# A change to a kernel

A Trainium2 kernel in raw Bass. Each change is traced through the code before it is run; then its result is given, and at the end why.

## The inputs

From the reference program:

~~~python
D_MODEL = 1024
BATCH = 1
SEQ = 256
DEPTH = 1
A_HEADS = 8
A_HEAD_DIM = 64
A_WIDTH = A_HEADS * A_HEAD_DIM
MOBA_BLOCK = 256
MOBA_TOPK = 3
MOBA_Q_CHUNK = 32
REL_BUCKETS = 32
REL_MAX_DIST = 128
B_HEADS = 8
B_HEAD_DIM = 64
B_WIDTH = B_HEADS * B_HEAD_DIM
DECAY_LORA = 64
AAA_LORA = 64
GATE_LORA = 160
GN_EPS = 64e-5
COL_A = 3 * A_WIDTH
COL_B = 3 * B_WIDTH + DECAY_LORA + AAA_LORA + GATE_LORA
COL_G = 2 * D_MODEL
TOTAL_IN = COL_A + COL_B + COL_G
PEER_HEADS = 8
PEER_NKEYS = 128
PEER_EXPERTS = PEER_NKEYS * PEER_NKEYS
PEER_TOPK = 16
PEER_QDIM = 256
PEER_HALF = PEER_QDIM // 2
PEER_CHUNK = 128
RMS_EPS = 1e-6
NEG = -1e30
kernel_name = 'moba_rwkv7_peer_hybrid'
_drawn_inputs = setup_inputs
def setup_inputs(seed: int = 0) -> dict:
    key = jax.random.key(seed)
    ks = jax.random.split(key, 26)
    f32 = jnp.float32
    L = DEPTH
    def nrm(k, shape, scale):
        return jax.random.normal(k, shape, f32) * scale
    ratio = jnp.arange(B_WIDTH, dtype=f32) / (B_WIDTH - 1)
    return {
        'x': nrm(ks[0], (BATCH, SEQ, D_MODEL), 1.0),
        'norm1_g': 1.0 + nrm(ks[1], (L, D_MODEL), 0.02),
        'w_in': nrm(ks[2], (L, D_MODEL, TOTAL_IN), D_MODEL ** -0.5),
        'rwkv_mu': jax.random.uniform(ks[3], (L, COL_B), f32),
        'w0': (-6.5 + 5.0 * ratio ** 0.85)[None, :] + nrm(ks[4], (L, B_WIDTH), 0.1),
        'w_lora_up': nrm(ks[5], (L, DECAY_LORA, B_WIDTH), 0.1),
        'a0': nrm(ks[6], (L, B_WIDTH), 0.1),
        'a_lora_up': nrm(ks[7], (L, AAA_LORA, B_WIDTH), AAA_LORA ** -0.5),
        'g_lora_up': nrm(ks[8], (L, GATE_LORA, B_WIDTH), GATE_LORA ** -0.5),
        'k_k': 0.85 + nrm(ks[9], (L, B_WIDTH), 0.05),
        'k_a': 1.0 + nrm(ks[10], (L, B_WIDTH), 0.05),
        'r_k': nrm(ks[11], (L, B_HEADS, B_HEAD_DIM), 0.1),
        'lnx_g': 1.0 + nrm(ks[12], (L, B_WIDTH), 0.02),
        'lnx_b': nrm(ks[13], (L, B_WIDTH), 0.02),
        'w_proj_a': nrm(ks[14], (L, A_WIDTH, D_MODEL), A_WIDTH ** -0.5),
        'w_proj_b': nrm(ks[15], (L, B_WIDTH, D_MODEL), B_WIDTH ** -0.5),
        'w_out': nrm(ks[16], (L, D_MODEL, D_MODEL), D_MODEL ** -0.5),
        'norm2_g': 1.0 + nrm(ks[17], (L, D_MODEL), 0.02),
        'peer_wq': nrm(ks[18], (L, D_MODEL, PEER_HEADS * PEER_QDIM), D_MODEL ** -0.5),
        'peer_subkeys': nrm(ks[19], (L, PEER_HEADS, 2, PEER_NKEYS, PEER_HALF), PEER_HALF ** -0.5),
        'peer_u': nrm(ks[20], (L, PEER_EXPERTS, D_MODEL), D_MODEL ** -0.5),
        'peer_v': nrm(ks[21], (L, PEER_EXPERTS, D_MODEL), 0.5),
        'rel_bias': nrm(ks[22], (A_HEADS, REL_BUCKETS), 0.5),
        'normf_g': 1.0 + nrm(ks[23], (D_MODEL,), 0.02),
    }
def setup_inputs(seed=0):
    import zlib
    import numpy as np
    out = dict(_drawn_inputs(seed))
    spreads = {}
    factors = {'lnx_g': 2.976, 'lnx_b': 2.873, 'normf_g': 2.902}
    for name, (base, spread) in spreads.items():
        noise = np.random.default_rng([zlib.crc32(name.encode()), seed]).standard_normal(out[name].shape)
        drawn = base * np.exp(spread * noise) if base else spread * noise
        out[name] = jnp.asarray(drawn.astype(out[name].dtype))
    for name, factor in factors.items():
        out[name] = (out[name] * factor).astype(out[name].dtype)
    return out
~~~

## The kernel

This version passes the check below. Parts that the changes do not touch are left out, as marked.

~~~python
import math
from contextlib import ExitStack
import concourse.bass as bass
from concourse import mybir
F32 = mybir.dt.float32
F32R = mybir.dt.float32r
BF16 = mybir.dt.bfloat16
U32 = mybir.dt.uint32
ALU = mybir.AluOpType
ACT = mybir.ActivationFunctionType
AX_X = mybir.AxisListType.X
P = 128
T = 256
NT = T // P
D = 1024
KT = D // P
HEADS = 8
HD = 64
W = HEADS * HD
CT = W // P
LORA = 64
GLORA = 160
NB_R = 16
NB_IN = 28
NB_GATE = 16
NKEYS = 128
TOPK = 16
RMS_EPS = 1e-6
GN_EPS = 64e-5
NEG = -1e30
LOWEST = -3.0e38
RAW = 4
HALF = NKEYS // 2
PICKS_AT = 12
V_N1, V_N2 = 0, 8
V_W0, V_A0, V_KK, V_KA, V_RK, V_LG, V_LB = 16, 20, 24, 28, 32, 36, 40
V_MU = 44
NMIX = 15
NVEC = V_MU + NMIX
C_ID, C_ONE, C_BLK, C_IOTA, C_M4, C_NM1, C_NM1T, C_LV = 0, 128, 256, 384, 512, 1024, 1152, 1280
LEVELS = [2, 4, 8, 16, 32, 64]
NCONST = C_LV + 128 * len(LEVELS)
def block_program(nc, x, w_in, w_proj, w_out, w_q, u_t, v_t, vecs, gain_row, lora_wa, lora_g, rel_bias_t, bucket_onehot,
                  consts, subkeys_t, out):
    with ExitStack() as ctx:
        def sb(name, shape, dt=F32):
            return ctx.enter_context(nc.sbuf_tensor(name, shape, dt))
        def sem(name):
            return ctx.enter_context(nc.semaphore(name))
        arena_at = -(-nc.sbuf_base // 32) * 32
        arena = sb("arena", [P, P * T])
        xT = sb("xT", [P, KT, T])
        xh = sb("xh", [P, KT, T], F32R)
        xl = sb("xl", [P, KT, T], F32R)
# ... lines 55 to 59 left out
        vec = sb("vec", [P, NVEC])
# ... lines 61 to 65 left out
        gt = sb("gt", [P, T])
        small = sb("small", [P, 96])
        rms = small[:, 56:60]
        kk_scale, gn_scale = small[:, 64:80], small[:, 80:96]
        PS = ctx.enter_context(nc.psum_tensor("PS", [P, 8, 512], F32))
        bias_dram = nc.dram_tensor("bias_rows", [HEADS, 512], F32, kind="Internal").ap()
        ident = con[:, C_ID:C_ID + P]
        ones = con[:, C_ONE:C_ONE + P]
# ... lines 74 to 80 left out
        def area(a, n, *shape):
            v = arena[:, a:a + n]
            if len(shape) == 2:
                return v.rearrange("p (a b) -> p a b", b=shape[1])
            if len(shape) == 3:
                return v.rearrange("p (a b c) -> p a b c", b=shape[1], c=shape[2])
            return v
        gates = area(0, 4096, 16, T)
        oh = nc.alloc_sbuf_tensor_at("oh", [P, KT, T], F32R, offset=arena_at + 4 * 4096)
        ol = nc.alloc_sbuf_tensor_at("ol", [P, KT, T], F32R, offset=arena_at + 4 * 6144)
# ... lines 91 to 93 left out
        sq = area(R0 + 10240, 2048, KT, T)
        xn = area(R0 + 15360, 2048, KT, T)
        q0, k0, v0 = NB_R, NB_R + CT, NB_R + 2 * CT
# ... lines 97 to 107 left out
        def slot(n):
            return area(R0 + 1024 * n, 1024, CT, T)
        gB, bonus, bh, kh, vtok = slot(0), slot(1), slot(4), slot(5), area(R0 + 6144, 1024, NT, W)
        KR = area(R0 + 2048, 2048, CT, 2, T)
# ... lines 112 to 115 left out
        E = area(R0 + 12288, CT * 2 * 129, CT, 2, 129)
# ... lines 117 to 120 left out
        X = area(R0 + 16384, 2048, 16, P)
        XT = area(R0 + 18432, 2048, 16, P)
# ... lines 123 to 125 left out
        ST = area(R0 + 24064, 256, CT, HD)
# ... lines 127 to 129 left out
        qT = area(16384, 4096, 16, T)
        subk = area(20480, 2048, 16, P)
        S = area(22528, 4096, 2, 16, P)
# ... lines 133 to 144 left out
        def query_reversed(a):
            return a.rearrange("p (n t) -> p n t", t=P)[:, :, ::-1]
        def bcast4(a):
            return con[:, a:a + P].unsqueeze(1).to_broadcast([P, 4, P])
        landed = [sem(f"unit_landed{j}") for j in range(RAW)]
        hi_made = sem("hi_made")
        lo_dve = sem("lo_made_by_vector")
        lo_pool = sem("lo_made_by_gpsimd")
        unit_done = sem("unit_multiplied")
        act_evac = sem("act_evacuated")
        dve_evac = sem("dve_evacuated")
# ... lines 156 to 161 left out
        sq_made, ss_made, rms_ps, scaled = sem("sq_made"), sem("ss_made"), sem("rms_spread"), sem("scaled")
        xh_made, xl_dve, xl_pool = sem("xh_made"), sem("xl_made_by_vector"), sem("xl_made_by_gpsimd")
        inv_made, root_made = sem("inverse_made"), sem("root_made")
# ... lines 165 to 180 left out
        p1_ps, p1_sb, x_ps, x_sb = sem("p1_ps"), sem("p1_sb"), sem("x_ps"), sem("x_sb")
        g_ps, g_sb, sk_ps, sk_sb, st_ps, st_sb = (sem("g_ps"), sem("g_sb"), sem("sk_ps"), sem("sk_sb"), sem("st_ps"),
                                                  sem("st_sb"))
        o_ps, o_sb, mu_ps, cen_sb, var_ps, ob_made = (sem("o_ps"), sem("o_sb"), sem("mu_ps"), sem("cen_sb"),
                                                      sem("var_ps"), sem("ob_made"))
        y_made, h_made = sem("y_made"), sem("h_made")
        subk_in, score_ps, score_sb = sem("subk_in"), sem("score_ps"), sem("score_sb")
        shift_made, exp_made, picks_made, picks_ps, picks_sb = (sem("shift_made"), sem("exp_made"), sem("picks_made"),
                                                                sem("picks_ps"), sem("picks_sb"))
        hot_made = sem("hot_made")
        hot_ps = sem("gates_made")
        gates_used = sem("gates_used")
        coef_made = sem("coef_made")
# ... lines 194 to 197 left out
        U_PROJ = NB_IN + NB_GATE
        U_OUT = U_PROJ + KT
        U_Q = U_OUT + KT
        U_U = U_Q + 2 * HEADS
        U_V = U_U + NKEYS
        block = ctx.enter_context(nc.Block())
        @block.sync
        def _(sp):
            def load(src, j):
                sp.dma_start(raw[:, j, :], src).then_inc(landed[j], 16)
            sp.dma_start(con[:, 0:C_M4], consts[:, 0:C_M4]).then_inc(const_in, 16)
            for n in range(NT):
                sp.dma_start(xin[:, n, :], x[P * n:P * n + P, :]).then_inc(x_in, 16)
            sp.dma_start(vec[:], vecs).then_inc(const_in, 16)
            for j in range(RAW):
                load(w_in[j], j)
# ... lines 214 to 246 left out
            with sp.Fori(1, 4) as i:
                for j in range(RAW):
                    sp.wait_ge(unit_done, 4 * i + (U_Q + j - 3))
                    load(w_q[4 * i + j], j)
            for j in range(RAW):
                sp.wait_ge(unit_done, U_U + j - 3)
                load(u_t[j], j)
            with sp.Fori(1, 32) as i:
                for j in range(RAW):
                    sp.wait_ge(unit_done, 4 * i + (U_U + j - 3))
                    load(u_t[4 * i + j], j)
            for j in range(RAW):
                sp.wait_ge(unit_done, U_V + j - 3)
                load(v_t[j], j)
            sp.wait_ge(coef_made, HALF + 2)
            sp.dma_start(gain_all, gain_row.to_broadcast([P, D])).then_inc(gain_in, 16)
            with sp.Fori(1, 32) as i:
                for j in range(RAW):
                    sp.wait_ge(unit_done, 4 * i + (U_V + j - 3))
                    load(v_t[4 * i + j], j)
            for n in range(4):
                sp.wait_ge(fin_sb, n + 1)
                sp.dma_start(out.rearrange("(n p) d -> n p d", p=P)[n // 2, :, 512 * (n % 2):512 * (n % 2) + 512],
                             result[:, n // 2, 512 * (n % 2):512 * (n % 2) + 512]).then_inc(stored, 16)
            sp.wait_ge(stored, 64)
        @block.tensor
        def _(pe):
            mm = nc.tensor.matmul
            LO_DVE_SKIP = U_OUT + 4 - NB_R
            def splits_ready(g, lo_sem, lo_count):
                pe.wait_ge(hi_made, g + 1)
                pe.wait_ge(lo_sem, lo_count)
            def product(ps, s, mh, ml, k0=0, k1=KT, tile_ready=None):
                for k in range(k0, k1):
                    if tile_ready:
                        tile_ready(k)
                    c = slice(P * k, P * k + P)
                    mm(ps, hi[:, s, c], mh[:, k, :], start=(k == k0), stop=False)
                    mm(ps, hi[:, s, c], ml[:, k, :], start=False, stop=False)
                    last = mm(ps, lo[:, s, c], mh[:, k, :], start=False, stop=(k == k1 - 1))
                return last
            def spread_rms(n):
                pe.wait_ge(root_made, n + 1)
                for t in range(NT):
                    last = mm(PS[:, 2, P * t:P * t + P], rms[:, t:t + 1].to_broadcast([P, P]), ident, start=True,
                              stop=True)
                last.then_inc(rms_ps, 1)
            def low_part_made(n):
                def wait(k):
                    if k < XL_POOL:
                        pe.wait_ge(xl_pool, XL_POOL * n + k + 1)
                    else:
                        pe.wait_ge(xl_dve, (KT - XL_POOL) * n + k - XL_POOL + 1)
                return wait
            pe.sem_inc(act_evac, 2)
            pe.sem_inc(hot_ps, 2)
            pe.wait_ge(x_in, 32)
            pe.wait_ge(const_in, 32)
            for b in range(4):
                for c in range(4):
                    k, n = 2 * b + c // 2, c % 2
                    last = nc.tensor.transpose(PS[:, 4 + b, P * c:P * c + P], xin[:, n, P * k:P * k + P], ident)
                last.then_inc(xt_ps, 1)
            spread_rms(0)
            def first_unit(i, j, tile_ready=None):
                splits_ready(4 * i + j, lo_dve, 4 * i + (j + 1))
                pe.wait_ge(act_evac, 4 * i + (j + 1))
                product(PS[:, j % 2, 0:T], j, xh, xl, tile_ready=tile_ready).then_inc(unit_done, 1)
            first_unit(0, 0, low_part_made(0))
            pe.wait_ge(lora_in, 80)
# ... lines 317 to 323 left out
            def in_unit(i, j):
                splits_ready(4 * i + j, lo_pool, 4 * i + (j + 1 - NB_R))
                pe.wait_ge(act_evac, 4 * i + (j + 1))
                product(PS[:, j % 2, 0:T], j, xh, xl).then_inc(unit_done, 1)
            def units(*gs):
                for g in gs:
                    in_unit(g // 4, g % 4)
# ... lines 331 to 344 left out
            def head_sums(bank, src):
                for n in range(NT):
                    for c in range(CT):
                        a = 8 * n + 2 * c
                        last = mm(PS[:, bank, a:a + 2], src[:, c, P * n:P * n + P], head_cols, start=True, stop=True)
                return last
            def spread_heads(bank, scale):
                for c in range(CT):
                    for n in range(NT):
                        a = 8 * n + 2 * c
                        b = T * (c % 2) + P * n
                        last = mm(PS[:, bank + c // 2, b:b + P], scale[:, HD * a:HD * a + P], ident, start=True,
                                  stop=True)
                return last
# ... lines 359 to 504 left out
            pe.wait_ge(gn_wide, 1)
            spread_heads(5, osb_flat).then_inc(gn_ps, 1)
            units(43)
            evacs = U_PROJ
            pe.wait_ge(act_evac, 2 + evacs)
            for g in range(U_PROJ, U_OUT):
                splits_ready(g, lo_pool, g + 1 - NB_R)
                if g >= U_PROJ + 2:
                    pe.wait_ge(dve_evac, g - U_PROJ - 1)
                product(PS[:, g % 2, 0:T], g % 4, oh, ol, 0, 4)
                pe.wait_ge(ob_made, 1)
                product(PS[:, g % 2, T:2 * T], g % 4, oh, ol, 4, 8).then_inc(unit_done, 1)
            def sum_squares(k):
                pe.wait_ge(sq_made, k + 1)
                for t in range(NT):
                    last = mm(PS[:, 2 + t, 0:1], sq[:, k, P * t:P * t + P], ones[:, 0:1], start=(k == 0),
                              stop=(k == KT - 1))
                return last
            for g in range(U_OUT, U_Q):
                splits_ready(g, *((lo_pool, g + 1 - NB_R) if g < U_OUT + 4 else (lo_dve, g + 1 - LO_DVE_SKIP)))
                if g >= U_OUT + 2:
                    pe.wait_ge(h_made, g - U_OUT - 1)
                else:
                    pe.wait_ge(dve_evac, g - U_PROJ - 1)
                product(PS[:, g % 2, 0:T], g % 4, xh, xl,
                        tile_ready=(lambda k: pe.wait_ge(y_made, k + 1)) if g == U_OUT else None
                        ).then_inc(unit_done, 1)
                if g >= U_OUT + 2:
                    sum_squares(g - U_OUT - 2)
            sum_squares(KT - 2)
            sum_squares(KT - 1).then_inc(ss_made, 1)
            spread_rms(1)
            def query_unit(i, j, tile_ready=None):
                splits_ready(4 * i + (U_Q + j), lo_dve, 4 * i + (U_Q + j + 1 - LO_DVE_SKIP))
                pe.wait_ge(act_evac, 4 * i + (U_PROJ + j + 1))
                product(PS[:, j % 2, 0:T], j, xh, xl, tile_ready=tile_ready).then_inc(unit_done, 1)
            for j in range(4):
                query_unit(0, j, None if j else low_part_made(1))
            with pe.Fori(1, 4) as i:
                for j in range(4):
                    query_unit(i, j)
            evacs += U_U - U_Q
            pe.wait_ge(act_evac, evacs + 2)
            pe.wait_ge(subk_in, 16)
            for m in range(8):
                n, q = m // 4, m % 4
                if m >= 4:
                    pe.wait_ge(score_sb, m - 3)
                for u in range(4 * q, 4 * q + 4):
                    last = mm(PS[:, 4 + m % 4, P * (u % 4):P * (u % 4) + P], qT[:, u, P * n:P * n + P], subk[:, u, :],
                              start=True, stop=True)
                last.then_inc(score_ps, 1)
            def expert_unit(i, j):
                splits_ready(4 * i + (U_U + j), lo_pool, 4 * i + (U_OUT + 4 - NB_R + j + 1))
                product(PS[:, U_BANKS[j], 0:T], j, xh, xl).then_inc(unit_done, 1)
            def gated_unit(i, j):
                n = 4 * i + (j - HALF)
                expert_unit(i, j)
                pe.wait_ge(hot_made, n + 1)
                pe.wait_ge(gates_used, n + 1)
                for k in range(4):
                    last = mm(PS[:, 2 + j % 2, P * k:P * k + P], oh1[:, j % 2, k, :], oh2[:, j % 2, k, :],
                              start=True, stop=True)
                last.then_inc(hot_ps, 1)
            pe.wait_ge(score_sb, 8)
            for j in range(4):
                expert_unit(0, j)
            with pe.Fori(1, PICKS_AT + 1) as i:
                for j in range(4):
                    pe.wait_ge(act_evac, 4 * i + (evacs + 2 + j - 3))
                    expert_unit(i, j)
            pe.wait_ge(picks_made, 1)
# ... lines 577 to 580 left out
            with pe.Fori(PICKS_AT + 1, HALF // 4) as i:
                for j in range(4):
                    pe.wait_ge(act_evac, 4 * i + (evacs + 2 + j - 3))
                    expert_unit(i, j)
            pe.wait_ge(picks_sb, 3)
            for j in range(4):
                pe.wait_ge(act_evac, evacs + 2 + HALF + j - 3)
                gated_unit(HALF // 4, j)
            with pe.Fori(HALF // 4 + 1, NKEYS // 4) as i:
# ... lines 590 to 592 left out
            evacs += NKEYS
            pe.wait_ge(act_evac, evacs + 2)
            pe.wait_ge(gates_used, HALF + 2)
            pe.wait_ge(zero_made, 1)
# ... lines 597 to 602 left out
            with pe.Fori(0, NKEYS // 4) as i:
                for j in range(4):
# ... lines 605 to 607 left out
                    for b in range(4):
# ... lines 609 to 613 left out
                        last = mm(o, gh[:, j, t], lo[:, j, c], start=False, stop=False, skip_group_check=True)
                    last.then_inc(unit_done, 1)
            for b in range(4):
                mm(PS[:, b, :], zeros[:, 0:P], zeros, start=False, stop=True,
                   skip_group_check=True).then_inc(acc_done, 1)
        @block.scalar
        def _(act):
            def make_hi(G, j):
                act.wait_ge(landed[j], 16 * G + 16)
                nc.scalar.copy(hi[:, j, :], raw[:, j, :]).then_inc(hi_made, 1)
            def next_hi(G, j):
                make_hi(G if j < 2 else G + 1, (j + 2) % 4)
            def rms_root(n):
                act.wait_ge(inv_made, n + 1)
                nc.scalar.activation(rms[:, 0:2], rms[:, 0:2], ACT.Sqrt).then_inc(root_made, 1)
            def operand_high(n):
                for k in range(KT):
                    act.wait_ge(scaled, KT * n + k + 1)
                    nc.scalar.copy(xh[:, k, :], xn[:, k, :]).then_inc(xh_made, 1)
            nc.scalar.preload_act_table(ACT.Sqrt)
            act.wait_ge(x_in, 32)
            for n in range(NT):
                nc.scalar.activation(sq.rearrange("p a b -> p (a b)")[:, D * n:D * n + D], xin[:, n, :], ACT.Square,
                                     accum_out=rms[:, n:n + 1]).then_inc(ss_made, 1)
            make_hi(0, 0)
            rms_root(0)
            operand_high(0)
            make_hi(0, 1)
            def in_evac(i, j):
                next_hi(i, j)
                act.wait_ge(unit_done, 4 * i + (j + 1))
                nc.scalar.copy(pT[:, 4 * i + j, :], PS[:, j % 2, 0:T]).then_inc(act_evac, 1)
            def gate_evac(*gs):
                for g in gs:
                    next_hi(g // 4, g % 4)
                    act.wait_ge(unit_done, g + 1)
                    nc.scalar.activation(gates[:, (g - NB_IN - 4) % NB_GATE, :], PS[:, g % 2, 0:T],
                                         ACT.Sigmoid).then_inc(act_evac, 1)
            in_evac(0, 0)
            act.wait_ge(rows_ps, 1)
            nc.scalar.copy(rowsb[0:HEADS, :], PS[0:HEADS, 3, :]).then_inc(rows_sb, 1)
            for j in range(1, 4):
                in_evac(0, j)
# ... lines 657 to 693 left out
            for n in range(NT):
                act.wait_ge(vA_ps, n + 1)
                nc.scalar.copy(vtokA[:, n, :], PS[:, 4 + n, :]).then_inc(vA_sb, 1)
            gate_evac(28, 29, 30, 31)
            for n, dst in enumerate((vtok[:, 0, :], vtok[:, 1, :], tokk, tokb)):
                act.wait_ge(tok_ps, n + 1)
                nc.scalar.copy(dst, PS[:, (6, 7, 2, 3)[n], :]).then_inc(tok_sb, 1)
            act.wait_ge(sc_max, 2)
            for h in range(HEADS):
# ... lines 703 to 705 left out
            for h in range(HEADS):
                act.wait_ge(pt_ps, h + 1)
                nc.scalar.copy(PT01[:, h, :], PS[:, h % 4, 0:T]).then_inc(pt_sb, 1)
                nc.scalar.copy(PT2[:, h, :], PS[:, h % 4, T:T + P]).then_inc(pt_sb, 1)
            gate_evac(32, 33, 34)
            for n in range(4 * len(LEVELS) - 4):
                act.wait_ge(flip_ps, n + 1)
                q = n % 4
                nc.scalar.copy(XT[:, 4 * q:4 * q + 4, :].rearrange("p a b -> p (a b)"), PS[:, q, :]).then_inc(flip_sb, 1)
            gate_evac(*range(35, 42))
            act.wait_ge(gn_inv, 1)
            nc.scalar.activation(gn_scale, gn_scale, ACT.Sqrt).then_inc(gn_root, 1)
            gate_evac(42, 43)
            for g in range(U_PROJ, U_Q):
                next_hi(g // 4, g % 4)
            nc.scalar.preload_act_table(ACT.Sqrt)
            rms_root(1)
            operand_high(1)
            with act.Fori(0, 4) as i:
                for j in range(4):
                    next_hi(i + U_Q // 4, j)
                    act.wait_ge(unit_done, 4 * i + (U_Q + j + 1))
                    nc.scalar.copy(qT[:, 4 * i + j, :], PS[:, j % 2, 0:T]).then_inc(act_evac, 1)
            for m in range(8):
                act.wait_ge(score_ps, m + 1)
                nc.scalar.copy(S[:, m // 4, 4 * (m % 4):4 * (m % 4) + 4, :].rearrange("p a b -> p (a b)"),
                               PS[:, 4 + m % 4, :]).then_inc(score_sb, 1)
            nc.scalar.preload_act_table(ACT.Gelu)
            with act.Fori(0, PICKS_AT) as i:
                for j in range(4):
                    next_hi(i + U_U // 4, j)
                    act.wait_ge(unit_done, 4 * i + (U_U + j + 1))
                    nc.scalar.activation(coef[:, 4 * i + j, :], PS[:, U_BANKS[j], 0:T], ACT.Gelu).then_inc(act_evac, 1)
            act.wait_ge(shift_made, 2)
            nc.scalar.activation(bvs, bvs, ACT.Exp).then_inc(exp_made, 1)
            nc.scalar.preload_act_table(ACT.Gelu)
            with act.Fori(PICKS_AT, HALF // 4) as i:
                for j in range(4):
                    next_hi(i + U_U // 4, j)
                    act.wait_ge(unit_done, 4 * i + (U_U + j + 1))
                    nc.scalar.activation(coef[:, 4 * i + j, :], PS[:, U_BANKS[j], 0:T], ACT.Gelu).then_inc(act_evac, 1)
            with act.Fori(HALF // 4, NKEYS // 4) as i:
                for j in range(4):
                    next_hi(i + U_U // 4, j)
                    act.wait_ge(unit_done, 4 * i + (U_U + j + 1))
                    h = PS[:, U_BANKS[j], 0:T]
                    nc.scalar.activation(h, h, ACT.Gelu).then_inc(act_evac, 1)
            def make_gh(i, j):
                act.wait_ge(unit_done, 4 * i + (U_V + j - 3))
                nc.scalar.copy(gh[:, j % 4, :], coef[:, 4 * i + j, :]).then_inc(gh_made, 1)
            act.wait_ge(coef_made, HALF + 2)
            make_gh(0, 0)
# ... lines 758 to 776 left out
        def _(pool):
            def make_lo(i, j):
                pool.wait_ge(hi_made, 4 * i + (j + 1))
                nc.gpsimd.tensor_tensor(lo[:, j, :], raw[:, j, :], hi[:, j, :].bitcast(F32),
                                        ALU.subtract).then_inc(lo_pool, 1)
            def operand_low(n):
                for k in range(XL_POOL):
                    pool.wait_ge(xh_made, KT * n + k + 1)
                    nc.gpsimd.tensor_tensor(xl[:, k, :], xn[:, k, :], xh[:, k, :].bitcast(F32),
                                            ALU.subtract).then_inc(xl_pool, 1)
            operand_low(0)
            with pool.Fori(NB_R // 4, NB_IN // 4 + 1) as i:
                for j in range(4):
                    make_lo(i, j)
            pool.wait_ge(mask_in, 16)
            for q in range(2):
                pool.wait_ge(mat_sb, 4 * q + 4)
                nc.gpsimd.tensor_tensor(XT[:, 4 * q:4 * q + 4, :], mats[:, 4 * q:4 * q + 4, 2, :], bcast4(C_NM1T),
                                        ALU.mult).then_inc(xt_masked, 1)
                pool.wait_ge(xt_masked, q + 1)
                nc.gpsimd.tensor_tensor(XT[:, 4 * q:4 * q + 4, :], XT[:, 4 * q:4 * q + 4, :], bcast4(C_ID),
                                        ALU.add).then_inc(xt_made, 1)
            with pool.Fori(NB_IN // 4 + 1, U_OUT // 4 + 1) as i:
                for j in range(4):
                    make_lo(i, j)
            operand_low(1)
            with pool.Fori(0, NKEYS // 4) as i:
                for j in range(4):
                    make_lo(i + U_U // 4, j)
        @block.vector
        def _(dve):
            steps = [0]
            def link(ins):
                steps[0] += 1
                ins.then_inc(dve_step, 1)
                dve.wait_ge(dve_step, steps[0])
            V = nc.vector
            def make_lo(g, j):
                dve.wait_ge(hi_made, g)
                V.tensor_tensor(lo[:, j, :], raw[:, j, :], hi[:, j, :].bitcast(F32),
                                ALU.subtract).then_inc(lo_dve, 1)
            def per_channel(a):
                return vec[:, a:a + 1]
            def rms_inverse(dst, src, inv):
                link(V.tensor_scalar(dst, src, 1.0 / D, RMS_EPS, ALU.mult, ALU.add))
                V.reciprocal(dst, dst).then_inc(inv, 1)
            def rms_scale(n, gain):
                dve.wait_ge(rms_ps, n + 1)
                for k in range(KT):
                    V.scalar_tensor_tensor(out=xn[:, k, :], in0=xT[:, k, :], scalar=per_channel(gain + k),
                                           in1=PS[:, 2, 0:T], op0=ALU.mult, op1=ALU.mult).then_inc(scaled, 1)
                for k in range(XL_POOL, KT):
                    dve.wait_ge(xh_made, KT * n + k + 1)
                    V.tensor_tensor(xl[:, k, :], xn[:, k, :], xh[:, k, :].bitcast(F32), ALU.subtract).then_inc(xl_dve, 1)
            V.memset(relb[0:64, :], NEG).then_inc(dve_step, 1)
            steps[0] += 1
            for b in range(4):
                dve.wait_ge(xt_ps, b + 1)
                V.tensor_copy(xT[:, 2 * b:2 * b + 2, :], PS[:, 4 + b, :].rearrange("p (a b) -> p a b", a=2)
                              ).then_inc(xt_sb, 1)
            dve.wait_ge(ss_made, NT)
            rms_inverse(rms[:, 0:2], rms[:, 0:2], inv_made)
            make_lo(1, 0)
            dve.wait_ge(xt_sb, 4)
            rms_scale(0, V_N1)
            for j in range(1, 4):
                make_lo(j + 1, j)
            with dve.Fori(1, NB_R // 4) as i:
                for j in range(4):
                    make_lo(4 * i + (j + 1), j)
            dve.wait_ge(act_evac, 2 + NB_R)
            m15 = pT[:, 0:NMIX, :]
            V.tensor_tensor(mix[:, :, 1:T], m15[:, :, 0:T - 1], m15[:, :, 1:T], ALU.subtract)
# ... lines 850 to 854 left out
            def split_out(dst0, src):
                link(V.tensor_copy(oh[:, dst0[0]:dst0[1], :], src))
                return V.tensor_tensor(ol[:, dst0[0]:dst0[1], :], src, oh[:, dst0[0]:dst0[1], :].bitcast(F32),
                                       ALU.subtract)
# ... lines 859 to 927 left out
            def bank4(b):
                return PS[:, b, :].rearrange("p (a b) -> p a b", a=4)
# ... lines 930 to 992 left out
            V.tensor_copy(osb_flat.rearrange("p (a b) -> p a b", b=HD),
                          gn_scale.unsqueeze(2).to_broadcast([P, 16, HD])).then_inc(gn_wide, 1)
            dve.wait_ge(gn_ps, 1)
            for b in range(2):
                last = V.tensor_tensor(ocen[:, 2 * b:2 * b + 2, :], ocen[:, 2 * b:2 * b + 2, :],
                                       PS[:, 5 + b, :].rearrange("p (a b) -> p a b", a=2), ALU.mult)
            link(last)
            link(V.tensor_tensor(ocen, ocen, bonus, ALU.add))
            split_out((4, 8), ocen).then_inc(ob_made, 1)
            ya, yb = xn[:, 0, :], xn[:, 1, :]
            dve.wait_ge(act_evac, 2 + U_PROJ)
            for g in range(U_PROJ, U_OUT):
                k = g - U_PROJ
                dve.wait_ge(unit_done, g + 1)
                V.tensor_tensor(ya, PS[:, g % 2, 0:T], gates[:, k, :], ALU.mult)
                last = V.tensor_tensor(yb, PS[:, g % 2, T:2 * T], gates[:, KT + k, :], ALU.mult)
                last.then_inc(dve_evac, 1)
                dve.wait_ge(dve_evac, k + 1)
                link(V.tensor_tensor(ya, ya, yb, ALU.add))
                link(V.tensor_copy(xh[:, k, :], ya))
                V.tensor_tensor(xl[:, k, :], ya, xh[:, k, :].bitcast(F32), ALU.subtract).then_inc(y_made, 1)
                dve.wait_ge(y_made, k + 1)
            for g in range(U_OUT, U_Q):
                if g >= U_OUT + 2:
                    make_lo(g + 3, (g + 2) % 4)
                k = g - U_OUT
                dve.wait_ge(unit_done, g + 1)
                V.tensor_tensor(xT[:, k, :], xT[:, k, :], PS[:, g % 2, 0:T], ALU.add).then_inc(h_made, 1)
                dve.wait_ge(h_made, k + 1)
                V.tensor_tensor(sq[:, k, :], xT[:, k, :], xT[:, k, :], ALU.mult).then_inc(sq_made, 1)
            dve.wait_ge(ss_made, NT + 1)
            rms_inverse(rms[:, 0:2].unsqueeze(2), PS[:, 2:4, 0:1], inv_made)
            rms_scale(1, V_N2)
            for j in (2, 3):
                make_lo(U_Q + j + 1, j)
            with dve.Fori(1, 4) as i:
                for j in range(4):
                    make_lo(4 * i + (U_Q + j + 1), j)
            for n in range(NT):
                dve.wait_ge(score_sb, 8)
                def top16(values, vals, idx):
                    N = len(values)
                    for u in range(N):
                        last = V.max(vals[u][:, 0:8], values[u])
                    link(last)
                    for u in range(N):
                        last = V.max_index(idx[u][:, 0:8], vals[u][:, 0:8], values[u])
                    link(last)
                    for u in range(N):
                        last = V.match_replace(values[u], vals[u][:, 0:8], values[u], LOWEST)
                    link(last)
                    for u in range(N):
                        last = V.max(vals[u][:, 8:16], values[u])
                    link(last)
                    for u in range(N):
                        last = V.max_index(idx[u][:, 8:16], vals[u][:, 8:16], values[u])
                    link(last)
# ... lines 1050 to 1091 left out
            def one_hots(i, j):
                dve.wait_ge(hot_ps, 4 * i + (j + 1))
                for k in range(4):
                    t = 16 * i + (4 * j + k)
                    V.tensor_scalar(oh1[:, j % 2, k, :], iota_ps, i1T[:, bass.ds(t, 1)], gT[:, bass.ds(t, 1)],
                                    ALU.is_equal, ALU.mult)
                V.tensor_tensor(oh2[:, j % 2], iota_ps.unsqueeze(1).to_broadcast([P, 4, P]),
                                i2T[:, bass.ds(16 * i + 4 * j, 4)].unsqueeze(2).to_broadcast([P, 4, P]),
                                ALU.is_equal).then_inc(hot_made, 1)
            def coefficients(i, j):
                n = 4 * i + j
                dve.wait_ge(hot_ps, n + 3)
                dve.wait_ge(coef_made, n + 2)
                c = coef[:, :, bass.ds(4 * n, 4)]
                V.tensor_tensor(c, PS[:, 2 + j % 2, :].rearrange("p (t k) -> p k t", t=4), c,
                                ALU.mult).then_inc(gates_used, 1)
                dve.wait_ge(act_evac, n + (2 + U_PROJ + 16 + HALF + 1))
                dve.wait_ge(gates_used, n + 3)
                c = coef[:, n + HALF, :]
                V.tensor_tensor(c, PS[:, U_BANKS[j], 0:T], c, ALU.mult).then_inc(coef_made, 1)
# ... lines 1112 to 1125 left out
            with dve.Fori(0, NKEYS // 4) as i:
                for j in range(4):
                    dve.wait_ge(gh_made, 4 * i + (j + 1))
                    V.tensor_tensor(gl[:, j, :], coef[:, 4 * i + j, :], gh[:, j, :].bitcast(F32),
                                    ALU.subtract).then_inc(gl_made, 1)
                    make_lo(4 * i + (U_V + j + 1), j)
            dve.wait_ge(gain_in, 16)
# ... lines 1133 to 1140 left out
                h = slice(512 * (b % 2), 512 * (b % 2) + 512)
                V.scalar_tensor_tensor(out=result[:, b // 2, h], in0=PS[:, b, :], scalar=rms[:, b // 2 * 2:b // 2 * 2 + 1],
                                       in1=gain_all[:, h], op0=ALU.mult, op1=ALU.mult).then_inc(fin_sb, 1)
XL_POOL = 5
S_BANKS = [6, 7, 2, 3]
U_BANKS = [0, 1, 4, 5]
REL_ROW = 1
BIAS_OUT, BIAS_IN = 5, 8
def chunk_head(m):
    return m // 8, HD * (m % 8 // 4), m % 4
def shape_constants(np):
    r = np.arange(P)
    c = np.zeros((P, NCONST), np.float32)
# ... lines 1154 to 1160 left out
    def lower_left(n):
        t, s = r[:, None], r[None, :]
        return (t // (2 * n) == s // (2 * n)) & (t // n % 2 == 1) & (s // n % 2 == 0)
# ... lines 1164 to 1179 left out
def kernel(**inputs):
# ... lines 1181 to 1185 left out
    def units(w):
        n = w.shape[1] // P
        return _np.ascontiguousarray(w.reshape(KT, P, n, P).transpose(2, 1, 0, 3)).reshape(n, P, D)
    def cols(a):
        return a.reshape(-1, P).T
# ... lines 1191 to 1222 left out
    for name, a in arrays.items():
        a = _np.ascontiguousarray(a)
        sent[f"in_{name}"] = a
        args.append(nc.dram_tensor(f"in_{name}", a.shape, _mybir.dt.from_np(a.dtype), kind="ExternalInput").ap())
    args.append(nc.dram_tensor("out_0", (T, D), F32, kind="ExternalOutput").ap())
# ... lines 1228 to 1231 left out
~~~

## The check

Each version is built for the chip and then run in the instruction-level simulator with its race detector on. The run must end, and the outputs must be finite and agree with the reference within bounds. A version can fail by a data race, a semaphore race, a deadlock, NaN or inf, wrong values, a read of memory that it has not written, or a refusal by the build. The simulator fills memory that was never written with NaN and refuses most reads of bytes that still belong to an earlier tile. The race detector takes semaphore waits and drains, with what follows from them, as order. Queue order serves between TensorE's matmuls and transposes, except in the row-tile case below; on another engine it does not order a compute instruction's write after an earlier compute instruction's read, whatever the distance. It also counts as data races, when nothing orders them, two engines on one PSUM bank and 32-partition quadrant, reads included; two matmuls from different row tiles of one tiling mode into one bank and quadrant; and two Pool instructions in which different Q7 cores both read or both write the same 16 partitions, the cores being counted from each operand's start partition. A wait on an engine's compute instruction covers its earlier compute instructions. Most reads of SBUF or PSUM bytes last written under another tensor's name are refused, padding included.

## Change 1, to the kernel above

~~~diff
--- before.py
+++ after.py
@@ -184,6 +184,9 @@
         o_ps, o_sb, mu_ps, cen_sb, var_ps, ob_made = (sem("o_ps"), sem("o_sb"), sem("mu_ps"), sem("cen_sb"),
                                                       sem("var_ps"), sem("ob_made"))
         y_made, h_made = sem("y_made"), sem("h_made")
+        ysum_made, yh_made = sem("gated_sum_made"), sem("y_high_made")
+        qh_made, ql_made, h_kept, sums_made = (sem("query_high_made"), sem("query_low_made"), sem("h_kept"),
+                                               sem("square_sums_made"))
         subk_in, score_ps, score_sb = sem("subk_in"), sem("score_ps"), sem("score_sb")
         shift_made, exp_made, picks_made, picks_ps, picks_sb = (sem("shift_made"), sem("exp_made"), sem("picks_made"),
                                                                 sem("picks_ps"), sem("picks_sb"))
@@ -272,7 +275,7 @@
         @block.tensor
         def _(pe):
             mm = nc.tensor.matmul
-            LO_DVE_SKIP = U_OUT + 4 - NB_R
+            LO_DVE_SKIP = U_Q - NB_R
             def splits_ready(g, lo_sem, lo_count):
                 pe.wait_ge(hi_made, g + 1)
                 pe.wait_ge(lo_sem, lo_count)
@@ -285,10 +288,10 @@
                     mm(ps, hi[:, s, c], ml[:, k, :], start=False, stop=False)
                     last = mm(ps, lo[:, s, c], mh[:, k, :], start=False, stop=(k == k1 - 1))
                 return last
-            def spread_rms(n):
+            def spread_rms(n, bank):
                 pe.wait_ge(root_made, n + 1)
                 for t in range(NT):
-                    last = mm(PS[:, 2, P * t:P * t + P], rms[:, t:t + 1].to_broadcast([P, P]), ident, start=True,
+                    last = mm(PS[:, bank, P * t:P * t + P], rms[:, t:t + 1].to_broadcast([P, P]), ident, start=True,
                               stop=True)
                 last.then_inc(rms_ps, 1)
             def low_part_made(n):
@@ -307,7 +310,7 @@
                     k, n = 2 * b + c // 2, c % 2
                     last = nc.tensor.transpose(PS[:, 4 + b, P * c:P * c + P], xin[:, n, P * k:P * k + P], ident)
                 last.then_inc(xt_ps, 1)
-            spread_rms(0)
+            spread_rms(0, 2)
             def first_unit(i, j, tile_ready=None):
                 splits_ready(4 * i + j, lo_dve, 4 * i + (j + 1))
                 pe.wait_ge(act_evac, 4 * i + (j + 1))
@@ -508,39 +511,40 @@
             evacs = U_PROJ
             pe.wait_ge(act_evac, 2 + evacs)
             for g in range(U_PROJ, U_OUT):
+                k = g - U_PROJ
                 splits_ready(g, lo_pool, g + 1 - NB_R)
-                if g >= U_PROJ + 2:
-                    pe.wait_ge(dve_evac, g - U_PROJ - 1)
-                product(PS[:, g % 2, 0:T], g % 4, oh, ol, 0, 4)
-                pe.wait_ge(ob_made, 1)
-                product(PS[:, g % 2, T:2 * T], g % 4, oh, ol, 4, 8).then_inc(unit_done, 1)
-            def sum_squares(k):
-                pe.wait_ge(sq_made, k + 1)
-                for t in range(NT):
-                    last = mm(PS[:, 2 + t, 0:1], sq[:, k, P * t:P * t + P], ones[:, 0:1], start=(k == 0),
-                              stop=(k == KT - 1))
-                return last
+                if k >= 3:
+                    pe.wait_ge(y_made, k - 2)
+                product(PS[:, PROJ_BANKS[k % 3], 0:T], g % 4, oh, ol, 0, 4)
+                if k == 0:
+                    pe.wait_ge(ob_made, 1)
+                product(PS[:, PROJ_BANKS[k % 3], T:2 * T], g % 4, oh, ol, 4, 8).then_inc(unit_done, 1)
             for g in range(U_OUT, U_Q):
-                splits_ready(g, *((lo_pool, g + 1 - NB_R) if g < U_OUT + 4 else (lo_dve, g + 1 - LO_DVE_SKIP)))
-                if g >= U_OUT + 2:
-                    pe.wait_ge(h_made, g - U_OUT - 1)
-                else:
-                    pe.wait_ge(dve_evac, g - U_PROJ - 1)
-                product(PS[:, g % 2, 0:T], g % 4, xh, xl,
-                        tile_ready=(lambda k: pe.wait_ge(y_made, k + 1)) if g == U_OUT else None
-                        ).then_inc(unit_done, 1)
-                if g >= U_OUT + 2:
-                    sum_squares(g - U_OUT - 2)
-            sum_squares(KT - 2)
-            sum_squares(KT - 1).then_inc(ss_made, 1)
-            spread_rms(1)
+                k = g - U_OUT
+                splits_ready(g, lo_pool, g + 1 - NB_R)
+                if k >= 4:
+                    pe.wait_ge(ql_made, k - 3)
+                    pe.wait_ge(sq_made, k - 3)
+                    pe.wait_ge(h_kept, k - 3)
+                product(PS[:, OUT_BANKS[k % 4], 0:T], g % 4, xh, xl,
+                        tile_ready=(lambda k: pe.wait_ge(y_made, k + 1)) if k == 0 else None).then_inc(unit_done, 1)
             def query_unit(i, j, tile_ready=None):
                 splits_ready(4 * i + (U_Q + j), lo_dve, 4 * i + (U_Q + j + 1 - LO_DVE_SKIP))
                 pe.wait_ge(act_evac, 4 * i + (U_PROJ + j + 1))
-                product(PS[:, j % 2, 0:T], j, xh, xl, tile_ready=tile_ready).then_inc(unit_done, 1)
-            for j in range(4):
-                query_unit(0, j, None if j else low_part_made(1))
-            with pe.Fori(1, 4) as i:
+                product(PS[:, j % 2, 0:T], j, oh, ol, tile_ready=tile_ready).then_inc(unit_done, 1)
+            query_unit(0, 0, lambda k: pe.wait_ge(ql_made, k + 1))
+            query_unit(0, 1)
+            query_unit(0, 2)
+            pe.wait_ge(sums_made, 1)
+            for t in range(NT):
+                last = mm(PS[:, 7, t:t + 1], gt[:, P * t:P * t + P], ones[:, 0:1], start=True, stop=True)
+            last.then_inc(ss_made, 1)
+            query_unit(0, 3)
+            query_unit(1, 0)
+            spread_rms(1, 6)
+            for j in range(1, 4):
+                query_unit(1, j)
+            with pe.Fori(2, 4) as i:
                 for j in range(4):
                     query_unit(i, j)
             evacs += U_U - U_Q
@@ -554,9 +558,9 @@
                     last = mm(PS[:, 4 + m % 4, P * (u % 4):P * (u % 4) + P], qT[:, u, P * n:P * n + P], subk[:, u, :],
                               start=True, stop=True)
                 last.then_inc(score_ps, 1)
-            def expert_unit(i, j):
-                splits_ready(4 * i + (U_U + j), lo_pool, 4 * i + (U_OUT + 4 - NB_R + j + 1))
-                product(PS[:, U_BANKS[j], 0:T], j, xh, xl).then_inc(unit_done, 1)
+            def expert_unit(i, j, tile_ready=None):
+                splits_ready(4 * i + (U_U + j), lo_pool, 4 * i + (U_Q - NB_R + j + 1))
+                product(PS[:, U_BANKS[j], 0:T], j, xh, xl, tile_ready=tile_ready).then_inc(unit_done, 1)
             def gated_unit(i, j):
                 n = 4 * i + (j - HALF)
                 expert_unit(i, j)
@@ -567,7 +571,8 @@
                               start=True, stop=True)
                 last.then_inc(hot_ps, 1)
             pe.wait_ge(score_sb, 8)
-            for j in range(4):
+            expert_unit(0, 0, low_part_made(1))
+            for j in range(1, 4):
                 expert_unit(0, j)
             with pe.Fori(1, PICKS_AT + 1) as i:
                 for j in range(4):
@@ -626,8 +631,8 @@
             def rms_root(n):
                 act.wait_ge(inv_made, n + 1)
                 nc.scalar.activation(rms[:, 0:2], rms[:, 0:2], ACT.Sqrt).then_inc(root_made, 1)
-            def operand_high(n):
-                for k in range(KT):
+            def operand_high(n, k0=0, k1=KT):
+                for k in range(k0, k1):
                     act.wait_ge(scaled, KT * n + k + 1)
                     nc.scalar.copy(xh[:, k, :], xn[:, k, :]).then_inc(xh_made, 1)
             nc.scalar.preload_act_table(ACT.Sqrt)
@@ -716,20 +721,38 @@
             act.wait_ge(gn_inv, 1)
             nc.scalar.activation(gn_scale, gn_scale, ACT.Sqrt).then_inc(gn_root, 1)
             gate_evac(42, 43)
-            for g in range(U_PROJ, U_Q):
+            for g in range(U_PROJ, U_OUT):
+                k = g - U_PROJ
                 next_hi(g // 4, g % 4)
+                act.wait_ge(ysum_made, k + 1)
+                nc.scalar.copy(xh[:, k, :], PS[:, PROJ_BANKS[k % 3], 0:T]).then_inc(yh_made, 1)
+            for g in range(U_OUT, U_Q):
+                k = g - U_OUT
+                next_hi(g // 4, g % 4)
+                h = PS[:, OUT_BANKS[k % 4], 0:T]
+                act.wait_ge(h_made, k + 1)
+                nc.scalar.activation(oh[:, k, :], h, ACT.Copy, scale=vec[:, V_N2 + k:V_N2 + k + 1]).then_inc(qh_made, 1)
+                nc.scalar.copy(xT[:, k, :], h).then_inc(h_kept, 1)
+            def query_evac(i, j):
+                next_hi(i + U_Q // 4, j)
+                act.wait_ge(unit_done, 4 * i + (U_Q + j + 1))
+                nc.scalar.copy(qT[:, 4 * i + j, :], PS[:, j % 2, 0:T]).then_inc(act_evac, 1)
             nc.scalar.preload_act_table(ACT.Sqrt)
+            for j in range(4):
+                query_evac(0, j)
             rms_root(1)
-            operand_high(1)
-            with act.Fori(0, 4) as i:
-                for j in range(4):
-                    next_hi(i + U_Q // 4, j)
-                    act.wait_ge(unit_done, 4 * i + (U_Q + j + 1))
-                    nc.scalar.copy(qT[:, 4 * i + j, :], PS[:, j % 2, 0:T]).then_inc(act_evac, 1)
+            for j in range(4):
+                query_evac(1, j)
+                if j:
+                    operand_high(1, 2 * j - 2, 2 * j)
+            operand_high(1, 6, 8)
+            with act.Fori(2, 4) as i:
+                for j in range(4):
+                    query_evac(i, j)
             for m in range(8):
                 act.wait_ge(score_ps, m + 1)
-                nc.scalar.copy(S[:, m // 4, 4 * (m % 4):4 * (m % 4) + 4, :].rearrange("p a b -> p (a b)"),
-                               PS[:, 4 + m % 4, :]).then_inc(score_sb, 1)
+                nc.scalar.activation(S[:, m // 4, 4 * (m % 4):4 * (m % 4) + 4, :].rearrange("p a b -> p (a b)"),
+                                     PS[:, 4 + m % 4, :], ACT.Copy, scale=rms[:, m // 4:m // 4 + 1]).then_inc(score_sb, 1)
             nc.scalar.preload_act_table(ACT.Gelu)
             with act.Fori(0, PICKS_AT) as i:
                 for j in range(4):
@@ -796,7 +819,7 @@
                 pool.wait_ge(xt_masked, q + 1)
                 nc.gpsimd.tensor_tensor(XT[:, 4 * q:4 * q + 4, :], XT[:, 4 * q:4 * q + 4, :], bcast4(C_ID),
                                         ALU.add).then_inc(xt_made, 1)
-            with pool.Fori(NB_IN // 4 + 1, U_OUT // 4 + 1) as i:
+            with pool.Fori(NB_IN // 4 + 1, U_Q // 4) as i:
                 for j in range(4):
                     make_lo(i, j)
             operand_low(1)
@@ -820,11 +843,12 @@
             def rms_inverse(dst, src, inv):
                 link(V.tensor_scalar(dst, src, 1.0 / D, RMS_EPS, ALU.mult, ALU.add))
                 V.reciprocal(dst, dst).then_inc(inv, 1)
-            def rms_scale(n, gain):
+            def rms_scale(n, gain, bank, k0=0, k1=KT):
                 dve.wait_ge(rms_ps, n + 1)
-                for k in range(KT):
+                for k in range(k0, k1):
                     V.scalar_tensor_tensor(out=xn[:, k, :], in0=xT[:, k, :], scalar=per_channel(gain + k),
-                                           in1=PS[:, 2, 0:T], op0=ALU.mult, op1=ALU.mult).then_inc(scaled, 1)
+                                           in1=PS[:, bank, 0:T], op0=ALU.mult, op1=ALU.mult).then_inc(scaled, 1)
+            def operand_low(n):
                 for k in range(XL_POOL, KT):
                     dve.wait_ge(xh_made, KT * n + k + 1)
                     V.tensor_tensor(xl[:, k, :], xn[:, k, :], xh[:, k, :].bitcast(F32), ALU.subtract).then_inc(xl_dve, 1)
@@ -838,7 +862,8 @@
             rms_inverse(rms[:, 0:2], rms[:, 0:2], inv_made)
             make_lo(1, 0)
             dve.wait_ge(xt_sb, 4)
-            rms_scale(0, V_N1)
+            rms_scale(0, V_N1, 2)
+            operand_low(0)
             for j in range(1, 4):
                 make_lo(j + 1, j)
             with dve.Fori(1, NB_R // 4) as i:
@@ -999,35 +1024,55 @@
             link(last)
             link(V.tensor_tensor(ocen, ocen, bonus, ALU.add))
             split_out((4, 8), ocen).then_inc(ob_made, 1)
-            ya, yb = xn[:, 0, :], xn[:, 1, :]
+            def y_low(k):
+                dve.wait_ge(yh_made, k + 1)
+                V.tensor_tensor(xl[:, k, :], PS[:, PROJ_BANKS[k % 3], 0:T], xh[:, k, :].bitcast(F32),
+                                ALU.subtract).then_inc(y_made, 1)
             dve.wait_ge(act_evac, 2 + U_PROJ)
-            for g in range(U_PROJ, U_OUT):
-                k = g - U_PROJ
-                dve.wait_ge(unit_done, g + 1)
-                V.tensor_tensor(ya, PS[:, g % 2, 0:T], gates[:, k, :], ALU.mult)
-                last = V.tensor_tensor(yb, PS[:, g % 2, T:2 * T], gates[:, KT + k, :], ALU.mult)
-                last.then_inc(dve_evac, 1)
-                dve.wait_ge(dve_evac, k + 1)
-                link(V.tensor_tensor(ya, ya, yb, ALU.add))
-                link(V.tensor_copy(xh[:, k, :], ya))
-                V.tensor_tensor(xl[:, k, :], ya, xh[:, k, :].bitcast(F32), ALU.subtract).then_inc(y_made, 1)
-                dve.wait_ge(y_made, k + 1)
-            for g in range(U_OUT, U_Q):
-                if g >= U_OUT + 2:
-                    make_lo(g + 3, (g + 2) % 4)
-                k = g - U_OUT
-                dve.wait_ge(unit_done, g + 1)
-                V.tensor_tensor(xT[:, k, :], xT[:, k, :], PS[:, g % 2, 0:T], ALU.add).then_inc(h_made, 1)
+            for k in range(KT):
+                pa, pb = PS[:, PROJ_BANKS[k % 3], 0:T], PS[:, PROJ_BANKS[k % 3], T:2 * T]
+                dve.wait_ge(unit_done, U_PROJ + k + 1)
+                V.tensor_tensor(pa, pa, gates[:, k, :], ALU.mult)
+                link(V.tensor_tensor(pb, pb, gates[:, KT + k, :], ALU.mult))
+                V.tensor_tensor(pa, pa, pb, ALU.add).then_inc(ysum_made, 1)
+                if k:
+                    y_low(k - 1)
+            y_low(KT - 1)
+            def query_low(k):
+                dve.wait_ge(qh_made, k + 1)
+                V.scalar_tensor_tensor(out=ol[:, k, :], in0=PS[:, OUT_BANKS[k % 4], 0:T], scalar=per_channel(V_N2 + k),
+                                       in1=oh[:, k, :].bitcast(F32), op0=ALU.mult, op1=ALU.subtract).then_inc(ql_made, 1)
+            def square(k):
+                h = PS[:, OUT_BANKS[k % 4], 0:T]
                 dve.wait_ge(h_made, k + 1)
-                V.tensor_tensor(sq[:, k, :], xT[:, k, :], xT[:, k, :], ALU.mult).then_inc(sq_made, 1)
+                V.tensor_tensor(sq[:, k, :], h, h, ALU.mult).then_inc(sq_made, 1)
+            for k in range(KT):
+                h = PS[:, OUT_BANKS[k % 4], 0:T]
+                dve.wait_ge(unit_done, U_OUT + k + 1)
+                V.tensor_tensor(h, xT[:, k, :], h, ALU.add).then_inc(h_made, 1)
+                if k:
+                    square(k - 1)
+                    query_low(k - 1)
+                if k == 6:
+                    make_lo(U_Q + 1, 0)
+            query_low(KT - 1)
+            square(KT - 1)
+            make_lo(U_Q + 2, 1)
+            dve.wait_ge(sq_made, KT)
+            V.tensor_reduce(gt[:], sq.rearrange("p k t -> p t k"), AX_X, ALU.add).then_inc(sums_made, 1)
+            make_lo(U_Q + 3, 2)
+            make_lo(U_Q + 4, 3)
             dve.wait_ge(ss_made, NT + 1)
-            rms_inverse(rms[:, 0:2].unsqueeze(2), PS[:, 2:4, 0:1], inv_made)
-            rms_scale(1, V_N2)
-            for j in (2, 3):
-                make_lo(U_Q + j + 1, j)
-            with dve.Fori(1, 4) as i:
+            rms_inverse(rms[:, 0:2], PS[:, 7, 0:2], inv_made)
+            for j in range(4):
+                make_lo(U_Q + 4 + j + 1, j)
+                if j:
+                    rms_scale(1, V_N2, 6, 2 * j - 2, 2 * j)
+            rms_scale(1, V_N2, 6, 6, 8)
+            with dve.Fori(2, 4) as i:
                 for j in range(4):
                     make_lo(4 * i + (U_Q + j + 1), j)
+            operand_low(1)
             for n in range(NT):
                 dve.wait_ge(score_sb, 8)
                 def top16(values, vals, idx):
@@ -1144,6 +1189,8 @@
 XL_POOL = 5
 S_BANKS = [6, 7, 2, 3]
 U_BANKS = [0, 1, 4, 5]
+PROJ_BANKS = [0, 1, 7]
+OUT_BANKS = [2, 3, 4, 5]
 REL_ROW = 1
 BIAS_OUT, BIAS_IN = 5, 8
 def chunk_head(m):
~~~

### Trace

1. Hunks in order.
 - Semaphores: `ysum_made`, `yh_made`, `qh_made`, `ql_made`, `h_kept` and `sums_made` are added.
 - `LO_DVE_SKIP` becomes `U_Q - NB_R`.
 - `spread_rms` takes a bank (2, then 6).
 - PE projection units rotate over banks 0, 1, 7 and wait on `y_made`. Output units rotate over 2, 3, 4, 5 and wait on `ql_made`, `sq_made`, `h_kept`. Query units multiply `oh`/`ol`; square sums go to bank 7.
 - `expert_unit(0, 0)` gains `low_part_made(1)`; its lo count is rebased.
 - ACT: `xh` is copied from PSUM, `oh` is a scaled copy, `xT` is copied back, `operand_high(1)` is spread among query evacuations, and scores are scaled by `rms`.
 - Pool: the lo loop runs to `U_Q // 4`.
 - DVE: gated sums, residual adds and squares work in PSUM; `query_low` is new, `gt` gets the reduction, and `operand_low(1)` comes late.
 - Tables `PROJ_BANKS` and `OUT_BANKS` are added.

2. Do the lo counts still match? U_PROJ = 44, U_OUT = 52, U_Q = 60, U_U = 76. Pool makes units 16..31, then groups 8..14, units 32..59: 44 increments. PE asks `g + 1 - NB_R`, which is 44 at g = 59. Expert unit 76 asks 60 - 16 + 1 = 45. DVE makes units 0..15, then 60 on; query unit 60 asks 60 + 1 - 44 = 17. The last, unit 75, asks 32, and DVE gives 16 + 16. The counts agree.

3. Can `make_lo(U_Q + 1, 0)` at k = 6 hang? It waits `hi_made` >= 61. ACT's `next_hi` at g = 58 makes unit 60, before its `h_made` >= 7 wait. The load into raw slot 0 needs unit 56 done, which is k = 4. That unit needs `ql_made`, `sq_made` and `h_kept` at 1, all given when DVE and ACT handle k = 0 and 1. No cycle there. The next ones, `make_lo(62, 1)` and later, follow `next_hi` at 59, 60, 61, the last two at the head of `query_evac(0, 0)` and `(0, 1)`. Unit 63's load needs unit 59 done, independent of DVE. DVE then waits `ss_made` 3; PE gives it after query units 60..62, whose lo parts are counts 17..19, already made. PE needs `act_evac` only up to the earlier evacuations. No cycle.

4. The projection banks. k = 0, 1, 2 write banks 0, 1, 7; k = 3 waits `y_made` 1, and k = 7 waits 5, the last user of bank 1. Bank 7's earlier readers on DVE precede `gn_wide`, which PE awaited. ACT copies `xh[:, k, :]` after `ysum_made` k + 1, and DVE returns to that bank only in `y_low(k)`, after `dve.wait_ge(yh_made, k + 1)`. Meanwhile DVE works on the next bank of the rotation. The ACT and DVE accesses of one bank are ordered.

5. Operands of `V.tensor_tensor(pa, pa, pb, ALU.add)`: both inputs are PSUM. The Trainium skill's page "PSUM — Partial Sum Buffer" says a VectorE instruction may take at most one tensor input from PSUM; with two, the second reads as zeros and no error is reported. On the chip y would lose its second branch. `V.tensor_tensor(sq[:, k, :], h, h, ALU.mult)` has the same defect. Whether the builder refuses this or the simulator models the zeros is not stated. It is a fault whose form is uncertain: H, F, or unnoticed.

6. The output banks between PE and the readers. k = 4 reuses bank 2 and waits all three counts at 1, covering DVE's `square(0)`, `query_low(0)` and ACT's copy. k = 7 waits 4 for bank 5. PE is ordered with both engines.

7. The output banks between ACT and DVE. DVE adds in bank `OUT_BANKS[k % 4]` and increments `h_made`. For k = 0, bank 2: ACT waits `h_made` 1, then reads bank 2 for `oh[:, 0, :]` (`qh_made`) and again for `xT[:, 0, :]` (`h_kept`). DVE adds k = 1 in bank 3, then runs `square(0)`, whose only wait is `dve.wait_ge(h_made, 1)`, its own semaphore. It reads bank 2. Does a wait order that read against ACT's two? `qh_made` is awaited only afterwards, in `query_low(0)`; DVE's preceding `unit_done` wait for k = 1 comes from PE, which does not wait for ACT's reads of k = 0. Nothing orders the pair in either direction.

8. The second pair: `query_low(0)` waits `qh_made` 1 and reads bank 2. ACT's next instruction, `nc.scalar.copy(xT[:, k, :], h).then_inc(h_kept, 1)`, also reads bank 2, and its completion is not implied by `qh_made`. DVE never waits `h_kept`. A middle trip, k = 4, is again bank 2 with the same waits. The last, k = 7, has `query_low(7)` then `square(7)` on bank 5, while ACT's `xT` copy may still read it. Both engines span all 128 partitions, so every quadrant coincides. The check counts this even for reads, and the PSUM page measures ScalarE-read with VectorE-read in one bank and quadrant as a collision.

9. `xT` itself: ACT overwrites tile k after `h_made` k + 1, so DVE's read is complete. `rms_scale(1, ...)` reads it after `rms_ps` 2, which follows ACT's `root_made`, after every `h_kept` copy. Ordered. `oh` is overwritten after `h_made` 1, hence after unit 52 and all projection reads.

10. Late low parts: PE formerly awaited `low_part_made(1)` before queries; now only after `score_sb` 8. `xn` is at R0 + 15360 and `S` at 22528..26624, and ACT writes `S` with no wait on `xl_pool` or `xl_dve`. R0's line is left out, so whether they overlap is not decided. If they do, these writes race the reads of `xn`.

11. Bank 6 holds the spread rms until `rms_scale` ends. ACT's `operand_high(1, 6, 8)` awaits `scaled` 16 before the last query evacuations, and PE's scores await those. Bank 7's two sums are read before `inv_made`, which leads through `root_made` to the same point. The score scale `rms[:, m // 4:m // 4 + 1]` is a [P, 1] SBUF operand, legal for ACT and written by `rms_root(1)`.

12. Weighing: the unordered ACT and DVE accesses of one output bank are present in every trip, and any run that reaches the output units has them. The forecast is a data race at the output banks, first at bank 2 with `square(0)` against ACT's reads. The two-PSUM-input instructions are the main rival, should the builder refuse them or wrong values be reported first.

Verdict before the run: it fails with a data race (chance of passing: 6 in 100).

### Result

The version was refused by the build.

~~~text
AssertionError: tensor_tensor: in0 and in1 cannot both be in PSUM; an instruction reads at most one non-scalar input from PSUM (copy one to SBUF first)
  line 1275, in kernel: block_program(nc, *args)
  line 829, in block_program: @block.vector
  line 1037, in _: V.tensor_tensor(pa, pa, pb, ALU.add).then_inc(ysum_made, 1)
~~~

## Trying a fix

Step 5 names it: line 1037's in0 and in1 are `pa` and `pb`, both in PSUM; line 829 only opens the block. `square` repeats the slip. One input of each needs SBUF: alternating `xn` tiles, and `xT`, whose `h_kept` wait also orders step 8's readers.

~~~diff
--- before.py
+++ after.py
@@ -550,4 +550,6 @@
             evacs += U_U - U_Q
             pe.wait_ge(act_evac, evacs + 2)
+            pe.wait_ge(xl_pool, 2 * XL_POOL)
+            pe.wait_ge(xl_dve, 2 * (KT - XL_POOL))
             pe.wait_ge(subk_in, 16)
             for m in range(8):
@@ -1034,6 +1036,7 @@
                 dve.wait_ge(unit_done, U_PROJ + k + 1)
                 V.tensor_tensor(pa, pa, gates[:, k, :], ALU.mult)
-                link(V.tensor_tensor(pb, pb, gates[:, KT + k, :], ALU.mult))
-                V.tensor_tensor(pa, pa, pb, ALU.add).then_inc(ysum_made, 1)
+                yb = xn[:, k % 2, :]
+                link(V.tensor_tensor(yb, pb, gates[:, KT + k, :], ALU.mult))
+                V.tensor_tensor(pa, pa, yb, ALU.add).then_inc(ysum_made, 1)
                 if k:
                     y_low(k - 1)
@@ -1044,7 +1047,6 @@
                                        in1=oh[:, k, :].bitcast(F32), op0=ALU.mult, op1=ALU.subtract).then_inc(ql_made, 1)
             def square(k):
-                h = PS[:, OUT_BANKS[k % 4], 0:T]
-                dve.wait_ge(h_made, k + 1)
-                V.tensor_tensor(sq[:, k, :], h, h, ALU.mult).then_inc(sq_made, 1)
+                dve.wait_ge(h_kept, k + 1)
+                V.tensor_tensor(sq[:, k, :], xT[:, k, :], xT[:, k, :], ALU.mult).then_inc(sq_made, 1)
             for k in range(KT):
                 h = PS[:, OUT_BANKS[k % 4], 0:T]
@@ -1056,6 +1058,6 @@
                 if k == 6:
                     make_lo(U_Q + 1, 0)
+            square(KT - 1)
             query_low(KT - 1)
-            square(KT - 1)
             make_lo(U_Q + 2, 1)
             dve.wait_ge(sq_made, KT)
~~~

Each add and square now has at most one PSUM input. Two `xn` tiles suffice: `y_low(k)` awaits `yh_made`, which follows the add, before trip k + 2 rewrites its tile. `square` before `query_low`, the last pair swapped, closes the bank race. `S` likely overlaps `xn`, so PE awaits 10 and 6 low parts before scores; their makers need no scores, so no cycle. Left-out aliases and the scaled `ACT.Copy` remain risks; passing is favoured. Chance of passing: 72 in 100.

The patched version passed the check.

The run confirms that the build accepts the patched lines and that the check passes; it was not run on a chip. The patch cures the fault. It gives up gating `pb` in place and squaring in PSUM. The two waits on PE rest on a guess at R0's left-out line; no run tested them alone, and they give up the overlap of the second low parts with the scores.

## Why change 1 failed

The deciding rule is the one-PSUM-input limit on a VectorE instruction, which the build enforces and the Trainium skill's page "PSUM — Partial Sum Buffer" gives. The unchanged kernel gated the two halves into `ya` and `yb`, slices of `xn` in SBUF, and squared tiles of `xT`, so neither the sum nor the square took two inputs from PSUM. The change moved both into PSUM and removed that protection.

On a chip. The build refuses this version, so no program exists and nothing reaches a chip.

The trace in hindsight. Step 5 quoted the very line and the rule, then left the form open as "H, F, or unnoticed". Step 12 ranked it below the bank race. The verdict rested on the assumption that a run would reach the output units, although steps 5 and 12 had named a refusal by the build as possible. The operands are visibly both slices of `PS`, the rule is categorical, and the build comes before any simulation. A refusal by the build should therefore have stood ahead of every fault that needs a run.

The race of steps 7 and 8 follows from the printed waits, but no run showed it. In the patched version `square` reads `xT` in SBUF after `h_kept` at k + 1, and `query_low` comes after it, so ACT's two reads of the bank come first. The overlap that step 10 leaves open was not shown by a run either.

Step 3 calls the load for unit 63 "independent of DVE". That is false: unit 59 waits `ql_made` and `sq_made` at 4, both from DVE. Those increments precede the `make_lo` that needs the load, so the conclusion of no cycle stands.

To carry over. When a change moves VectorE intermediates from SBUF into PSUM, check every two-tensor instruction for two PSUM inputs, squares of one operand included. Rank such a breach of an operand rule, which the build can refuse, ahead of any race that needs a run.
